# A change to a kernel

A Trainium2 kernel in raw Bass for eight cores. Each change is traced through the code before it is run; then its result is given, and at the end why.

## The inputs

From the reference program:

~~~python
D_MODEL = 1024
BATCH = 4
SEQ = 8192
DEPTH = 1
ATT_HEADS = 8
ATT_KV_HEADS = 2
ATT_HEAD_DIM = 64
WINDOW = 128
ATT_BLOCK = 128
RET_HEADS = 4
RET_QK_DIM = 64
RET_V_DIM = 128
RET_CHUNK = 128
ROT_BASE = 10000.0
ATT_WIDTH = ATT_HEADS * ATT_HEAD_DIM
ATT_KV_WIDTH = ATT_KV_HEADS * ATT_HEAD_DIM
RET_QK_WIDTH = RET_HEADS * RET_QK_DIM
RET_WIDTH = RET_HEADS * RET_V_DIM
MIX_WIDTH = ATT_WIDTH + RET_WIDTH
IN_SPLITS = (ATT_WIDTH, ATT_KV_WIDTH, ATT_KV_WIDTH, ATT_WIDTH,
             RET_QK_WIDTH, RET_QK_WIDTH, RET_WIDTH, RET_WIDTH)
IN_WIDTH = sum(IN_SPLITS)
RMS_EPS = 1e-6
GN_EPS = 1e-6
NEG_INF = -1e30
kernel_name = "hymba_swa_sink_retention_hybrid"
def setup_inputs(seed: int = 0) -> dict:
    key = jax.random.key(seed)
    ks = jax.random.split(key, 8)
    x = jax.random.normal(ks[0], (BATCH, SEQ, D_MODEL), jnp.float32)
    norm_g = 1.0 + 0.02 * jax.random.normal(ks[1], (DEPTH, D_MODEL), jnp.float32)
    w_in = jax.random.normal(ks[2], (DEPTH, D_MODEL, IN_WIDTH), jnp.float32) * D_MODEL ** -0.5
    att_sinks = 0.5 * jax.random.normal(ks[3], (DEPTH, ATT_HEADS), jnp.float32)
    ret_gn_g = 1.0 + 0.02 * jax.random.normal(ks[4], (DEPTH, RET_WIDTH), jnp.float32)
    w_out = jax.random.normal(ks[5], (DEPTH, MIX_WIDTH, D_MODEL), jnp.float32) * MIX_WIDTH ** -0.5
    final_g = 1.0 + 0.02 * jax.random.normal(ks[6], (D_MODEL,), jnp.float32)
    return {"x": x, "norm_g": norm_g, "w_in": w_in, "att_sinks": att_sinks,
            "ret_gn_g": ret_gn_g, "w_out": w_out, "final_g": final_g}
~~~

## The kernel

This version passes the check below. Parts that the changes do not touch are left out, as marked.

~~~python
import math
from contextlib import ExitStack
import numpy as np
import ml_dtypes
import concourse.bass as bass
import concourse.mybir as mybir
from concourse.bass_utils import run_bass_kernel_spmd
F32 = mybir.dt.float32
BF16 = mybir.dt.bfloat16
AF = mybir.ActivationFunctionType
ALU = mybir.AluOpType
AX = mybir.AxisListType
D = 1024
NCORES = 8
SEQ = 8192
HALF = SEQ // 2
CH = 128
RMS_EPS = 1e-6
GN_EPS = 1e-6
NEG = -30000.0
ATT_SCALE = 64 ** -0.5
SCHEDULE = True
SP_LEAD, TR_LEAD = 250, 120
NPE = 2
DEFAULT_OPTS = dict(
# ... lines 26 to 40 left out
G_BANKS = (3, 4, 5, 6)
A_RV, A_AK, A_AV, A_RQ, A_RK = 0, 512, 640, 768, 1024
B_AQ, B_AZ, B_RZ = 0, 512, 1024
WA = 1280
WB = 1536
WP = 1280
class Buf:
    __slots__ = ("name", "last_w", "readers", "excl", "owner")
    def __init__(self, name, excl=False):
        self.owner = None
        self.name = name
        self.last_w = None
        self.readers = []
        self.excl = excl
class Op:
    __slots__ = ("eng", "fn", "deps", "signals", "val", "queue", "inc", "wait_all", "idx", "cost", "t0", "t1",
                 "urg", "alts", "is_dma", "tag")
    def __init__(self, alts, queue, inc, wait_all, is_dma):
        self.alts = alts
        self.eng = next(iter(alts)) if len(alts) == 1 else None
# ... lines 61 to 73 left out
class Sched:
    ENGS = ("pe", "act", "dve", "pool", "sp")
    CROSS_CHUNK = ("kTa", "Vaug", "Sbfp", "S", "Mk", "const", "misc", "W", "wstage", "c", "junk", "tb", "gate", "qk")
    def __init__(self):
        self.cur_chunk = None
        self.streams = {e: [] for e in self.ENGS}
        self.queues = {}
        self.n_ops = 0
        self.cur_tag = 'init'
    def add(self, eng, fn=None, reads=(), writes=(), dmaq=None, wait_all=False, cost=None):
        if isinstance(eng, str):
            alts = {eng: fn}
        elif isinstance(eng, dict):
            alts = dict(eng)
        else:
            alts = {e: fn for e in eng}
        if dmaq is None:
            op = Op(alts, None, 1, False, False)
        else:
            op = Op(alts, dmaq, 16, wait_all, True)
        deps = []
        seen = set()
        is_pe = op.eng == "pe"
        def dep(o):
            if o is None or o is op or id(o) in seen:
                return
            if is_pe and o.eng == "pe" and not o.is_dma and dmaq is None:
                return
            seen.add(id(o))
            deps.append(o)
        for b in reads:
            dep(b.last_w)
            if b.excl:
                for r in b.readers:
                    if r.eng is None or op.eng is None or r.eng != op.eng:
                        dep(r)
        for b in writes:
            dep(b.last_w)
            for r in b.readers:
                dep(r)
        for b in reads:
            b.readers.append(op)
            if (b.owner is not None and self.cur_chunk is not None and b.owner != self.cur_chunk
                    and not b.name.startswith(self.CROSS_CHUNK)):
                raise AssertionError(f"slot {b.name} holds chunk {b.owner} but stage {self.cur_tag} of chunk "
                                     f"{self.cur_chunk} reads it")
        for b in writes:
            b.last_w = op
            b.readers = []
            b.owner = self.cur_chunk
        for o in deps:
            o.signals = True
        op.deps = deps
        if dmaq is not None:
            op.signals = True
        op.idx = self.n_ops
        op.tag = self.cur_tag
        if cost is not None:
            op.cost = dict(cost)
        self.n_ops += 1
        for e in alts:
            self.streams[e].append(op)
        return op
    def estimate_costs(self):
        class Rec:
            def __init__(self):
                self.name = None
                self.args = None
                self.kw = None
            def __getattr__(self, name):
                def f(*a, **kw):
                    self.name, self.args, self.kw = name, a, kw
                    return None
                return f
        def free_size(ap):
            n = 1
            for d in ap.shape[1:]:
                n *= d
            return n
# ... lines 153 to 194 left out
    def schedule(self, window=40, lat=0.2, dma_lat=4.5, urgency=True, bin_us=0.5, bias=None, bias_pre=None):
# ... lines 196 to 205 left out
        INF = 1 << 60
# ... lines 207 to 223 left out
        def ready_time(op):
            t = 0.0
            for d in op.deps:
                if d.t1 is None:
                    return None
                t = max(t, d.t1 + lat)
            return t
        BIN = self.bin_us
        while remaining:
            best = None
            cand = {}
            for e in self.ENGS:
# ... lines 236 to 246 left out
                while i < n and cnt < w:
# ... lines 248 to 258 left out
                    i += 1
            for fin, st, e, op in cand.values():
                key = (int(st / BIN), op.urg, st, op.idx)
                if best is None or key < best[0]:
                    best = (key, e, op, st)
            assert best is not None, "scheduler deadlock"
            _, e, op, st = best
            op.t0 = st
            op.eng = e
            op.fn = op.alts[e]
            if e == "sp":
                free_at[e] = st + op.cost[e]
                dma_free = max(st + 1.0, dma_free) + op.cost["dma"]
                op.t1 = dma_free + 1.0
            else:
                op.t1 = st + op.cost[e]
                free_at[e] = op.t1
            remaining -= 1
# ... lines 277 to 279 left out
    def finalize(self):
        self.totals = {}
        self.queues = {}
        for e in self.ENGS:
            for op in self.streams[e]:
                if op.eng is None:
                    op.eng = e
                    op.fn = op.alts[e]
                if op.eng != e:
                    continue
# ... lines 290 to 303 left out
    def emit(self, nc, block, sems, final_waits):
        engmap = {"pe": block.tensor, "act": block.scalar, "dve": block.vector,
                  "pool": block.gpsimd, "sp": block.sync}
        for eng in self.ENGS:
            stream = self.streams[eng]
            def body(e, stream=stream, eng=eng):
                waited = {}
                for op in stream:
# ... lines 312 to 316 left out
                    if op.signals:
                        ins.then_inc(sems[op.queue], op.inc)
                if eng == "sp":
                    for q in final_waits:
                        if self.totals.get(q, 0) > 0:
                            e.wait_ge(sems[q], self.totals[q])
            engmap[eng](body)
def build_program(NP, NM, opts=None):
    NT = NP + NM
    opts = dict(DEFAULT_OPTS, **(opts or {}))
    nc = bass.Bass("TRN2", target_bir_lowering=False)
    S = Sched()
    es = ExitStack()
    def dram(name, shape, dt, kind="ExternalInput"):
        return nc.dram_tensor(name, list(shape), dt, kind=kind).ap()
    x_d = dram("x_all", [NT * CH, D], F32)
    cs_d = dram("cs_pre", [128, NP * 64], F32)
    dk_d = dram("dk_pre", [128, NP * 4], F32)
    tab_d = dram("tabs", [NM * CH, 512], F32)
    wk_d = dram("w_k", [128, 8 * 256], F32)
    wr_d = dram("w_r", [8 * 128, 2 * WP], F32)
    wo_d = dram("w_o", [D, D], F32)
    g_d = dram("g_col", [128, 8], F32)
    fg_d = dram("fg_rep", [128, D], F32)
    gn_d = dram("gn_col", [128, 4], F32)
    snk_d = dram("sinks_rep", [128, 8], F32)
    msk_d = dram("masks", [128, 512], BF16)
    cz_d = dram("causal01", [128, 512], F32)
    cd_d = dram("cdtab", [128, 256], F32)
    idb_d = dram("ident_bf", [128, 128], BF16)
    out_d = dram("out", [NM * CH, D], F32, kind="ExternalOutput")
    def sb(name, shape, dt):
        return es.enter_context(nc.sbuf_tensor(name, list(shape), dt))
    Wa = sb("Wa", [128, 8, WA], BF16)
    Wb = sb("Wb", [128, 8, WB], BF16)
    Wo = sb("Wo", [128, 8, D], BF16)
    g_col = sb("g_col_s", [128, 8], F32)
    vmean = sb("vmean", [128, 4], F32)
    fg_rep = sb("fg_rep_s", [128, D], F32)
    gn_col = sb("gn_col_s", [128, 8], F32)
    sinks = sb("sinks_s", [128, 8], F32)
    negsinkmax = sb("negsinkmax", [128, 1], F32)
    masks = sb("masks_s", [128, 512], BF16)
    causal = sb("causal_s", [128, 512], F32)
    cdtab = sb("cdtab_s", [128, 256], F32)
    ident_bf = sb("ident_bf_s", [128, 128], BF16)
    chalf = sb("chalf", [128, 8], F32)
    neghalf = sb("neghalf", [128, 8], F32)
    cst = sb("cst", [128, 8], F32)
    sinkmax = sb("sinkmax", [128, 1], F32)
    ones_bf = sb("ones_bf", [128, 128], BF16)
    sinks2 = sb("sinks2", [128, 8], F32)
    b_const = Buf("const")
    b_Wa_k, b_Wa_rest, b_Wb, b_Wo = ([Buf(f"{n}{k}") for k in range(8)] for n in ("Wak", "War", "Wb", "Wo"))
    b_Wa = b_Wa_k + b_Wa_rest
    NST = 3
    wstage = [sb(f"wstage{i}", [128, WP], F32) for i in range(NST)]
    b_wstage = [Buf(f"wstage{i}") for i in range(NST)]
    def slots(name, n, shape, dt):
        return [sb(f"{name}{i}", shape, dt) for i in range(n)], [Buf(f"{name}{i}") for i in range(n)]
    NX = 7
    xs, b_xs = slots("xs", NX, [128, D], F32)
    NTB = 5
    tb_all = sb("tb", [128, NTB * 512], F32)
    tb = [tb_all[:, i * 512:(i + 1) * 512] for i in range(NTB)]
    b_tb = [Buf(f"tb{i}") for i in range(NTB)]
    junk = sb("junk", [128, D], BF16)
    b_junk = Buf("junk")
    stat, b_stat = slots("stat", 4, [128, 4], F32)
    hh, b_hh = slots("hh", 2, [128, D], BF16)
    hT, b_hT = slots("hT", 2, [128, D], BF16)
    aqT, b_aqT = slots("aqT", 2, [128, 512], BF16)
    NKV = 4
    kTa = [[sb(f"kTa{i}_{g}", [128, 128], BF16) for g in range(2)] for i in range(NKV)]
    b_kTa = [Buf(f"kTa{i}") for i in range(NKV)]
    Vaug, b_Vaug = slots("Vaug", NKV, [128, 2, 65], BF16)
    rotu, b_rotu = slots("rotu", 1, [128, 512], F32)
    rotw, b_rotw = slots("rotw", 1, [128, 512], F32)
    qkp_all = sb("qkp", [128, 2 * 1024 + 128], BF16)
    qkp = [qkp_all[:, i * 1024:(i + 1) * 1024] for i in range(2)]
    b_qk = [Buf(f"qk{i}") for i in range(2)]
    qkT, b_qkT = slots("qkT", 2, [128, 8, 128], BF16)
    rv, b_rv = slots("rv", 3, [128, 512], BF16)
    gate_all = sb("gate", [128, 2048], F32)
    gate = [gate_all[:, i * 1024:(i + 1) * 1024] for i in range(2)]
    b_gate = [Buf(f"gate{i}") for i in range(2)]
    dkt = sb("dkt", [128, NP * 4], F32)
    b_dkt = Buf("c_dkt")
    PT = [[sb(f"PT{i}_{u}", [128, 1024], BF16) for u in range(2)] for i in range(2)]
    b_PT = [[Buf(f"PT{i}_{u}") for u in range(2)] for i in range(2)]
    qk_pre = [PT[1][i // 2][:, (i % 2) * 512:(i % 2 + 1) * 512] for i in range(4)]
    b_qk_pre = [Buf(f"qkpre{i}") for i in range(4)]
    sqq, b_sqq = slots("sqq", 1, [128, 512], BF16)
    sqk, b_sqk = slots("sqk", 1, [128, 128], BF16)
    Mq, b_Mq = slots("Mq", 2, [128, 2], F32)
    Mk, b_Mk = slots("Mk", 3, [128, 2], F32)
    tmpc, b_tmpc = slots("tmpc", 2, [128, 8], F32)
    negC, b_negC = slots("negC", 2, [128, 2], F32)
    osq, b_osq = slots("osq", 1, [128, 512], F32)
    esk, b_esk = slots("esk", 2, [128, 8], F32)
    scD, b_scD = slots("scD", 2, [128, 512], BF16)
    Sst = sb("Sst", [128, 2, 128], F32)
    b_S = Buf("S")
    Sbf, b_Sbf = slots("Sbfp", 2, [128, 2, 128], BF16)
    den, b_den = slots("den", 2, [128, 16], F32)
    gns, b_gns = slots("gns", 2, [128, 12], F32)
    gg, b_gg = slots("gg", 1, [128, 512], F32)
    mix, b_mix = slots("mix", 2, [128, D], BF16)
    mixT, b_mixT = slots("mixT", 2, [128, D], BF16)
    yy, b_yy = slots("yy", 2, [128, D], F32)
    pre_slots = list(zip(hh + PT[0] + [mixT[0]] + mix + [mixT[1]], b_hh + b_PT[0] + [b_mixT[0]] + b_mix + [b_mixT[1]]))
    NHS = len(pre_slots)
    pre_slots = [pre_slots[(i - NP) % NHS] for i in range(NHS)]
    hh, b_hh = [a for a, _ in pre_slots], [b for _, b in pre_slots]
    def hx(c):
        return c % NHS if c < NP else (NP + (c - NP) % 2) % NHS
    Gbf, GT = yy[0][:].bitcast(BF16), yy[1][:].bitcast(BF16)
    b_Gbf, b_GT = b_yy
    stat2, b_stat2 = slots("stat2", 2, [128, 4], F32)
    ps_all = es.enter_context(nc.psum_tensor("ps", [128, 8 * 512], F32))
    banks = [ps_all[:, i * 512:(i + 1) * 512] for i in range(8)]
    b_bank = [Buf(f"bank{i}", excl=True) for i in range(8)]
    pools = {k: list(v) for k, v in opts["pools"].items()}
    rr = {"A": 0, "B": 0}
    def alloc(pool):
        lst = pools[pool]
        i = lst[rr[pool] % len(lst)]
        rr[pool] += 1
        return banks[i], b_bank[i]
    def alloc_pair(pool):
        lst = pools[pool]
        rr[pool] += rr[pool] % 2
        i = lst[rr[pool] % len(lst)]
        rr[pool] += 2
        return ps_all[:, i * 512:(i + 2) * 512], [b_bank[i], b_bank[i + 1]]
    qnames = ["pe", "act", "dve", "pool", "const", "constB", "cs0", "cs1", "dkt", "th0", "th1", "tm0", "tm1", "tq0", "tq1"]
    qnames += [f"ws{i}" for i in range(NST)]
    qnames += [f"xl{i}" for i in range(NX)] + [f"tl{i}" for i in range(5)] + [f"st{i}" for i in range(2)]
    sems = {q: es.enter_context(nc.semaphore(q)) for q in qnames}
    block = es.enter_context(nc.Block())
    def dma(eng_ap_out, eng_ap_in):
        return lambda e: e.dma_start(out=eng_ap_out, in_=eng_ap_in)
    def _flt(engines):
        if not opts["use_pool"]:
            e2 = tuple(x for x in engines if x != "pool")
            return e2 if e2 else engines
        return engines
    def cp(out, in_, engines=("act", "dve")):
        engines = _flt(engines)
        d = {}
        for en in engines:
            if en == "act":
                d[en] = lambda e: e.activation(out=out, in_=in_, func=AF.Copy)
            else:
                d[en] = lambda e: e.tensor_copy(out=out, in_=in_)
        return d
    def tt(out, in0, in1, op, engines=("dve", "pool")):
        engines = _flt(engines)
        return {en: (lambda e: e.tensor_tensor(out=out, in0=in0, in1=in1, op=op)) for en in engines}
    def scale_rows(out, in_, col, n, engines=("act", "dve", "pool")):
        engines = _flt(engines)
        d = {}
        for en in engines:
            if en == "act":
                d[en] = lambda e: e.activation(out=out, in_=in_, func=AF.Copy, scale=col)
            elif en == "dve":
                d[en] = lambda e: e.tensor_scalar(out=out, in0=in_, scalar1=col, scalar2=None, op0=ALU.mult)
            else:
                d[en] = lambda e: e.tensor_tensor(out=out, in0=in_, in1=col.to_broadcast([128, n]), op=ALU.mult)
        return d
    consts = [(ident_bf, idb_d), (g_col, g_d)]
    consts_late = [(gn_col[:, 0:4], gn_d), (sinks, snk_d), (cdtab, cd_d), (masks, msk_d), (causal, cz_d), (fg_rep, fg_d)]
    for t, d_ in consts:
        last_const = S.add("sp", dma(t[:, :], d_[:, :]), writes=[Buf("c")], dmaq="const", wait_all=True)
    b_const.last_w = last_const
    last_const.signals = True
    b_constB = Buf("constB")
    b_misc = Buf("misc")
    b_gnc, b_vmean = Buf("misc_gnc"), Buf("misc_vmean")
    S.add("pool", lambda e: e.memset(neghalf[:], -0.5), writes=[b_misc])
    S.add("pool", lambda e: e.memset(chalf[:], 0.5), writes=[b_misc])
    S.add("pool", lambda e: e.memset(cst[:, 0:1], -ATT_SCALE), writes=[b_misc])
    S.add("pool", lambda e: e.memset(cst[:, 1:2], -1.0), writes=[b_misc])
    S.add("pool", lambda e: e.memset(ones_bf[:], 1.0), writes=[b_misc])
    S.add("pool", lambda e: e.memset(cst[:, 2:3], -0.5 * ATT_SCALE), writes=[b_misc])
    def memset_all(t, val, buf, eng="pool"):
        S.add(eng, lambda e, t=t, val=val: e.memset(t[:], val), writes=[buf])
    for i in range(NKV):
        for g in range(2):
            memset_all(kTa[i][g], 0.0, b_kTa[i])
        memset_all(Vaug[i], 2.0, b_Vaug[i])
    S.add("pool", lambda e: e.memset(qkp_all[:], 0.0), writes=b_qk)
    memset_all(Sst, 0.0, b_S)
    def emit_late_consts():
        for t, d_ in consts_late:
            lc = S.add("sp", dma(t[:, :], d_[:, :]), writes=[Buf("c")], dmaq="constB", wait_all=True)
        b_constB.last_w = lc
        lc.signals = True
        S.add("dve", lambda e: e.tensor_scalar(out=sinks2[:], in0=sinks[:], scalar1=math.log(2.0), scalar2=None, op0=ALU.add),
              reads=[b_constB], writes=[b_misc])
        S.add("dve", lambda e: e.tensor_reduce(out=sinkmax[:], in_=sinks[:], axis=AX.X, op=ALU.max),
              reads=[b_constB], writes=[b_misc])
        S.add("dve", lambda e: e.tensor_scalar(out=negsinkmax[:], in0=sinkmax[:], scalar1=-1.0, scalar2=None,
                                               op0=ALU.mult),
              reads=[b_misc], writes=[b_misc])
        S.add("dve", lambda e: e.tensor_scalar(out=gn_col[:, 4:8], in0=gn_col[:, 0:4], scalar1=0.5, scalar2=None, op0=ALU.mult),
              reads=[b_constB], writes=[b_gnc])
    cast_rr = [0]
    def stage_slot():
        si = cast_rr[0] % NST
        cast_rr[0] += 1
        return wstage[si], b_wstage[si], f"ws{si}"
    def cast(dst, src, col, st_buf, b_dst, gn=False):
        n = dst.shape[-1]
        if col is None:
            alts = {"act": lambda e: e.activation(out=dst, in_=src, func=AF.Copy),
                    "pool": lambda e: e.tensor_copy(out=dst, in_=src)}
        else:
            alts = {"act": lambda e: e.activation(out=dst, in_=src, func=AF.Copy, scale=col),
                    "pool": lambda e: e.tensor_tensor(out=dst, in0=src, in1=col.to_broadcast([128, n]), op=ALU.mult)}
        if not gn:
            alts.pop("pool")
        S.add(alts, reads=[st_buf, b_const] + ([b_gnc] if gn else []), writes=[b_dst])
    def load_wk(half):
        st_t, b_st, q = stage_slot()
        S.add("sp", dma(st_t[:, 0:1024], wk_d[:, half * 1024:(half + 1) * 1024]), writes=[b_st], dmaq=q)
        for i in range(4):
            kb = half * 4 + i
            cast(Wa[:, kb, A_RK:WA], st_t[:, i * 256:(i + 1) * 256], g_col[:, kb:kb + 1], b_st, b_Wa_k[kb])
    def load_wr(kb, part):
        st_t, b_st, q = stage_slot()
        S.add("sp", dma(st_t[:, :], wr_d[kb * 128:(kb + 1) * 128, part * WP:(part + 1) * WP]), writes=[b_st], dmaq=q)
        col = g_col[:, kb:kb + 1]
        if part == 1:
            cast(Wb[:, kb, 256:WB], st_t[:, :], col, b_st, b_Wb[kb])
            return
        v = st_t[:, 0:512].rearrange("p (h e) -> p h e", h=4)
        S.add("dve", lambda e: e.tensor_reduce(out=vmean[:], in_=v, axis=AX.X, op=ALU.add),
              reads=[b_st], writes=[b_vmean])
        S.add("dve", lambda e: e.tensor_scalar(out=vmean[:], in0=vmean[:], scalar1=col,
                                               scalar2=1.0 / 128, op0=ALU.mult, op1=ALU.mult),
              reads=[b_vmean, b_const], writes=[b_vmean])
        S.add("dve", lambda e: e.scalar_tensor_tensor(
            out=Wa[:, kb, 0:512].rearrange("p (h e) -> p h e", h=4), in0=v, scalar=col,
            in1=vmean[:].unsqueeze(2).to_broadcast([128, 4, 128]), op0=ALU.mult, op1=ALU.subtract),
            reads=[b_st, b_vmean, b_const], writes=[b_Wa_rest[kb]])
        cast(Wa[:, kb, 512:1024], st_t[:, 512:1024], col, b_st, b_Wa_rest[kb])
        cast(Wb[:, kb, 0:256], st_t[:, 1024:1280], col, b_st, b_Wb[kb])
    def load_wo(kb):
        st_t, b_st, q = stage_slot()
        S.add("sp", dma(st_t[:, 0:D], wo_d[kb * 128:(kb + 1) * 128, :]), writes=[b_st], dmaq=q)
        cast(Wo[:, kb, :], st_t[:, 0:D], gn_col[:, kb:kb + 1] if kb >= 4 else None, b_st, b_Wo[kb], True)
    w_tasks = {}
    for i in range(16):
        w_tasks.setdefault(min(-4 + (30 * i) // 15, -4 + (i * (NP - 2)) // 15), []).append(
            lambda i=i: load_wr(i // 2, i % 2))
    for i in range(8):
        w_tasks.setdefault(NP - 6 + i, []).append(lambda i=i: load_wo(i))
    def is_main(c):
        return c >= NP
    def st_load(c):
        sx = c % NX
        S.add("sp", dma(xs[sx][:], x_d[c * CH:(c + 1) * CH, :]), writes=[b_xs[sx]], dmaq=f"xl{sx}")
    tb_order = [4, 0, 1, 2, 3]
    NPH = min(NP, 16)
    def load_cs(i):
        lo, hi = (0, NPH) if i == 0 else (16, NP)
        S.add("sp", dma(gate_all[:, lo * 64:hi * 64], cs_d[:, lo * 64:hi * 64]), writes=[b_gate[i]], dmaq=f"cs{i}")
    def st_gen(c):
        if c % 2:
            return
        sl = (c // 2) % 4
        for k in range(2):
            o = tb[sl][:, k * 256:(k + 1) * 256].rearrange("p (c h i) -> p c h i", c=2, h=4)
            cs = gate_all[:, c * 64:(c + 2) * 64].rearrange("p (c k i) -> p k c i", c=2, k=2)[:, k]
            dk = dkt[:, c * 4:(c + 2) * 4].rearrange("p (c h) -> p c h", c=2)
            S.add("pool", lambda e, o=o, cs=cs, dk=dk: e.tensor_tensor(
                out=o, in0=cs.unsqueeze(2).to_broadcast([128, 2, 4, 32]),
                in1=dk.unsqueeze(3).to_broadcast([128, 2, 4, 32]), op=ALU.mult),
                reads=[b_gate[c // 16], b_dkt], writes=[b_tb[sl]], cost={"pool": 0.65})
    def tbx(c):
        return tb_order[(c - NP) % NTB]
    def st_tload(c):
        if is_main(c):
            src, dst = tab_d[(c - NP) * CH:(c - NP + 1) * CH, :], tb[tbx(c)]
        else:
            st_gen(c)
            return
        S.add("sp", dma(dst, src), writes=[b_tb[tbx(c)]], dmaq=f"tl{tbx(c)}")
    def st_front(c):
        sx, st = c % NX, c % 4
        S.add("act", lambda e: e.activation(out=junk[:], in_=xs[sx][:], func=AF.Square,
                                            accum_out=stat[st][:, 0:1]),
              reads=[b_xs[sx]], writes=[b_junk, b_stat[st]])
        S.add("dve", lambda e: e.tensor_scalar(out=stat[st][:, 1:2], in0=stat[st][:, 0:1], scalar1=1.0 / D,
                                               scalar2=RMS_EPS, op0=ALU.mult, op1=ALU.add),
              reads=[b_stat[st]], writes=[b_stat[st]])
        S.add("pool", lambda e: e.tensor_tensor(out=stat[st][:, 2:3], in0=stat[st][:, 1:2],
                                                in1=neghalf[:, 0:1], op=ALU.pow),
              reads=[b_stat[st], b_misc], writes=[b_stat[st]])
        S.add(scale_rows(hh[hx(c)][:], xs[sx][:], stat[st][:, 2:3], D,
                         engines=(opts["hscale_main"] if is_main(c) else opts["hscale_pre"])),
              reads=[b_xs[sx], b_stat[st]], writes=[b_hh[hx(c)]])
    def dma_tr(out, in_, b_out, b_in, q):
        S.add("sp", lambda e: e.dma_start_transpose(out=out.rearrange("p (k t) -> p k t", k=8), in_=in_),
              reads=[b_in], writes=[b_out], dmaq=q, cost={"sp": 1.25, "dma": 4.0})
    def st_T(c):
        if c >= NP + NPE:
            dma_tr(hT[c % 2][:], hh[hx(c)][:], b_hT[c % 2], b_hh[hx(c)], f"th{c % 2}")
            return
        bank, bb = alloc("A")
        pb = bank.bitcast(BF16)
        for kb in range(8):
            S.add("pe", lambda e, kb=kb: e.transpose(pb[:, kb * 128:(kb + 1) * 128],
                                                     hh[hx(c)][:, kb * 128:(kb + 1) * 128], ident_bf[:]),
                  reads=[b_hh[hx(c)], b_const], writes=[bb])
        S.add(cp(hT[c % 2][:], pb[:, 0:1024]), reads=[bb], writes=[b_hT[c % 2]])
    def mm_tok(bank, bb, c0, W, b_W, w0, n, c):
        for kb in range(8):
            S.add("pe", lambda e, kb=kb: e.matmul(bank[:, c0:c0 + n], lhsT=hT[c % 2][:, kb * 128:(kb + 1) * 128],
                                                  rhs=W[:, kb, w0:w0 + n], start=(kb == 0), stop=(kb == 7)),
                  reads=[b_hT[c % 2]] + b_W, writes=[bb])
    def mm_feat(bank, bb, c0, W, b_W, w0, c):
        for kb in range(8):
            S.add("pe", lambda e, kb=kb: e.matmul(bank[:, c0:c0 + 128], lhsT=W[:, kb, w0:w0 + 128],
                                                  rhs=hT[c % 2][:, kb * 128:(kb + 1) * 128],
                                                  start=(kb == 0), stop=(kb == 7)),
                  reads=[b_hT[c % 2]] + b_W, writes=[bb])
    def ev_kv(c, bank, bb):
        sk = c % NKV
        for g in range(2):
            S.add(cp(kTa[sk][g][g * 64:(g + 1) * 64, :], bank[g * 64:(g + 1) * 64, 0:128]),
                  reads=[bb], writes=[b_kTa[sk]])
        S.add(cp(Vaug[sk][:, :, 0:64], bank[:, 128:256].rearrange("p (g d) -> p g d", g=2)),
              reads=[bb], writes=[b_Vaug[sk]])
    def ev_rot(c, bank, bb, nqk):
# ... lines 653 to 674 left out
        S.add("dve", lambda e: e.tensor_tensor(out=u, in0=src, in1=cC.unsqueeze(2).to_broadcast([128, ng, 2, 32]),
                                               op=ALU.mult),
              reads=[bb, b_tb[t3]], writes=[b_rotu[0]])
        S.add("dve", lambda e: e.tensor_tensor(out=w, in0=src, in1=cS.unsqueeze(2).to_broadcast([128, ng, 2, 32]),
                                               op=ALU.mult),
              reads=[bb, b_tb[t3]], writes=[b_rotw[0]])
        S.add(tt(oo[0], spl(u[:, :, 0, :]), spl(w[:, :, 1, :]), ALU.subtract),
# ... lines 682 to 684 left out
    def ev_rv(c, bank, bb, c0=0):
        S.add(cp(rv[c % 3][:], bank[:, c0:c0 + 512]), reads=[bb], writes=[b_rv[c % 3]])
    def norm_q(c, g):
        if g != 0:
            return
        small, bb = alloc("A")
        S.add("pe", lambda e: e.matmul(small[:, 0:512], lhsT=ones_bf[:], rhs=sqq[0][:], start=True, stop=True),
              reads=[b_sqq[0], b_misc], writes=[bb])
        S.add("dve", lambda e: e.tensor_reduce(out=Mq[c % 2][:, 0:1], in_=small[:, 0:512], axis=AX.X, op=ALU.max),
              reads=[bb], writes=[b_Mq[c % 2]])
    def norm_k(c):
        small, bb = alloc("A")
        S.add("pe", lambda e: e.matmul(small[:, 0:128], lhsT=ones_bf[:], rhs=sqk[0][:], start=True, stop=True),
              reads=[b_sqk[0], b_misc], writes=[bb])
        S.add("dve", lambda e: e.tensor_reduce(out=Mk[c % 3][:, 0:1], in_=small[:, 0:128], axis=AX.X, op=ALU.max),
              reads=[bb], writes=[b_Mk[c % 3]])
    def ev_sqk(c, bank, bb):
        S.add("act", lambda e: e.activation(out=sqk[0][:], in_=bank[:, 0:128], func=AF.Square),
              reads=[bb], writes=[b_sqk[0]])
    def shift_chain(c):
        s2 = c % 2
        T_ = tmpc[s2]
# ... lines 707 to 711 left out
        S.add("dve", lambda e: e.tensor_scalar(out=negC[s2][:, 0:1], in0=T_[:, 2:3], scalar1=cst[:, 2:3],
                                               scalar2=negsinkmax[:], op0=ALU.mult, op1=ALU.min),
              reads=[b_tmpc[s2], b_misc], writes=[b_negC[s2]])
        S.add("act", lambda e: e.activation(out=esk[s2][:], in_=sinks2[:], func=AF.Exp, bias=negC[s2][:, 0:1],
                                            scale=1.0),
              reads=[b_misc, b_negC[s2]], writes=[b_esk[s2]])
    pk_bank = [None]
# ... lines 719 to 721 left out
        bank, bb = pk_bank[0]
# ... lines 723 to 733 left out
        s2 = c % 2
# ... lines 735 to 769 left out
    def st_R(c):
        S.add("sp", lambda e: e.dma_start_transpose(out=qkT[c % 2][:], in_=qkp[c % 2]),
              reads=[b_qk[c % 2]], writes=[b_qkT[c % 2]], dmaq=f"tq{c % 2}", cost={"sp": 1.25, "dma": 4.0})
    def st_SC(c):
        s2 = c % 2
        m = c - NP
        sk_cur, sk_prev = c % NKV, (c - 1) % NKV
        for blk in range(2):
# ... lines 778 to 780 left out
            for g in range(2):
                if first:
                    S.add("pe", lambda e, bank=bank, g=g: e.matmul(bank[:, g * 512:(g + 1) * 512], lhsT=ident_bf[:],
                                                                   rhs=masks[:], start=True, stop=False),
                          reads=[b_const, b_constB], writes=[bb[g]])
                S.add("pe", lambda e, bank=bank, sk=sk, g=g, first=first: e.matmul(
                    bank[:, g * 512:(g + 1) * 512], lhsT=kTa[sk][g][:], rhs=aqT[s2][:], start=(not first), stop=True),
                    reads=[b_kTa[sk], b_aqT[s2]], writes=[bb[g]])
            S.add("act", lambda e, blk=blk, bank=bank: e.activation(out=PT[s2][blk][:], in_=bank, func=AF.Exp,
                                                                    bias=negC[s2][:, 0:1], scale=ATT_SCALE),
                  reads=bb + [b_negC[s2]], writes=[b_PT[s2][blk]] + (b_qk_pre if c == NP + 1 else []))
            if first:
# ... lines 793 to 797 left out
    def st_scT(c):
        s2 = c % 2
        bank, bb = alloc("B")
        for j in range(2):
            for r in range(2):
                q = r * 2 + j
                S.add("pe", lambda e, j=j, r=r, q=q: e.matmul(
                    bank[:, q * 128:(q + 1) * 128], lhsT=qkT[s2][:, r * 4 + 2 + j, :], rhs=qkT[s2][:, r * 4 + j, :],
                    start=True, stop=True), reads=[b_qkT[s2]], writes=[bb])
        S.add("dve", lambda e: e.tensor_tensor(out=scD[s2][:], in0=bank, in1=causal[:], op=ALU.mult),
              reads=[bb, b_constB], writes=[b_scD[s2]])
    def st_PV(c):
        s2 = c % 2
        sk_cur, sk_prev = c % NKV, (c - 1) % NKV
        pair, bb = alloc_pair("B")
# ... lines 813 to 828 left out
        ga = gate[s2][:, 0:512].rearrange("p (h d) -> p h d", h=8)
        S.add(tt(ga, ga, den[s2][:, 8:16].unsqueeze(2).to_broadcast([128, 8, 64]), ALU.mult),
              reads=[b_den[s2], b_gate[s2]], writes=[b_gate[s2]])
        S.add("dve", lambda e: e.tensor_tensor(
            out=mix[s2][:, 0:512].rearrange("p (g j d) -> p g j d", g=2, j=4), in0=v[:, :, :, 0:64],
            in1=gate[s2][:, 0:512].rearrange("p (g j d) -> p g j d", g=2, j=4), op=ALU.mult),
            reads=bb + [b_gate[s2]], writes=[b_mix[s2]])
    def st_KV(c):
        sn = (c + 1) % 2
        bank, bb = alloc("B")
# ... lines 839 to 845 left out
        for j in range(2):
            S.add("dve", lambda e, j=j: e.scalar_tensor_tensor(
                out=Sst[:, j, :], in0=Sst[:, j, :], scalar=cdtab[:, j * 128:j * 128 + 1], in1=bank[:, j * 128:(j + 1) * 128],
                op0=ALU.mult, op1=ALU.add), reads=[bb, b_S, b_constB], writes=[b_S])
        S.add(cp(Sbf[sn][:], Sst[:], ("act", "dve", "pool")), reads=[b_S], writes=[b_Sbf[sn]])
    def st_G(c):
        for j in range(2):
            for half in range(2):
                gi = G_BANKS[j * 2 + half]
                S.add("pe", lambda e, j=j, half=half, gi=gi: e.matmul(
                    banks[gi][:, 0:512], lhsT=qk_pre[(c // 2) % 4][:, (c % 2) * 256 + j * 128:(c % 2) * 256 + (j + 1) * 128],
                    rhs=hh[hx(c)][:, half * 512:(half + 1) * 512], start=(c == 0), stop=(c == NP - 1)),
                    reads=[b_hh[hx(c)], b_qk_pre[(c // 2) % 4]], writes=[b_bank[gi]])
        if c < NP - 1:
            return
        for i in range(4):
            S.add(cp(Gbf[:, i * 512:(i + 1) * 512], banks[G_BANKS[i]][:, 0:512]),
                  reads=[b_bank[G_BANKS[i]]], writes=[b_Gbf])
    def st_GT(c):
        for j in range(2):
            bank, bb = alloc("A")
            pb = bank.bitcast(BF16)
            for kb in range(8):
                S.add("pe", lambda e, kb=kb, j=j, pb=pb: e.transpose(
                    pb[:, kb * 128:(kb + 1) * 128], Gbf[:, j * 1024 + kb * 128:j * 1024 + (kb + 1) * 128], ident_bf[:]),
                    reads=[b_Gbf, b_const], writes=[bb])
            S.add(cp(GT[:, j * 1024:(j + 1) * 1024], pb[:, 0:1024]), reads=[bb], writes=[b_GT])
    def st_GF(c):
        bank, bb = alloc("A")
        for j in range(2):
            for kb in range(8):
                S.add("pe", lambda e, kb=kb, j=j: e.matmul(
                    bank[:, j * 256:(j + 1) * 256], lhsT=GT[:, j * 1024 + kb * 128:j * 1024 + (kb + 1) * 128],
                    rhs=Wa[:, kb, A_RV:A_RV + 512].rearrange("p (r j e) -> p j r e", r=2, j=2)[:, j],
                    start=(kb == 0), stop=(kb == 7)),
                    reads=[b_GT] + b_Wa_rest, writes=[bb])
        kv = bank.rearrange("p (j x) -> p j x", j=2)
        for r in range(2):
            S.add("dve", lambda e, r=r: e.tensor_copy(out=Sst[r * 64:(r + 1) * 64, :, :],
                                                      in_=kv[r * 64:(r + 1) * 64, :, r * 128:(r + 1) * 128]),
                  reads=[bb], writes=[b_S])
        S.add(cp(Sbf[NP % 2][:], Sst[:], ("act", "dve", "pool")), reads=[b_S], writes=[b_Sbf[NP % 2]])
    def st_OR(c):
        s2 = c % 2
        bank, bb = alloc("B")
        for j in range(2):
            for r in range(2):
                q = r * 2 + j
                S.add("pe", lambda e, q=q: e.matmul(
                    bank[:, q * 128:(q + 1) * 128], lhsT=scD[s2][:, q * 128:(q + 1) * 128],
                    rhs=rv[c % 3][:, q * 128:(q + 1) * 128],
                    start=True, stop=False), reads=[b_scD[s2], b_rv[c % 3]], writes=[bb])
                S.add("pe", lambda e, j=j, r=r, q=q: e.matmul(
                    bank[:, q * 128:(q + 1) * 128], lhsT=qkT[s2][:, r * 4 + j, :], rhs=Sbf[s2][:, j, :],
                    start=False, stop=True), reads=[b_qkT[s2], b_Sbf[s2]], writes=[bb])
        G = gns[s2]
        S.add("act", lambda e: e.activation(out=osq[0][:], in_=bank, func=AF.Square), reads=[bb], writes=[b_osq[0]])
        S.add("dve", lambda e: e.tensor_reduce(out=G[:, 0:4], in_=osq[0][:].rearrange("p (h e) -> p h e", h=4),
                                               axis=AX.X, op=ALU.add), reads=[b_osq[0]], writes=[b_gns[s2]])
        S.add("dve", lambda e: e.tensor_scalar(out=G[:, 4:8], in0=G[:, 0:4], scalar1=1.0 / 128, scalar2=GN_EPS,
                                               op0=ALU.mult, op1=ALU.add),
              reads=[b_gns[s2]], writes=[b_gns[s2]])
        S.add("pool", lambda e: e.tensor_tensor(out=G[:, 8:12], in0=G[:, 4:8], in1=neghalf[:, 0:4], op=ALU.pow),
              reads=[b_gns[s2], b_misc], writes=[b_gns[s2]])
        S.add("dve", lambda e: e.tensor_tensor(out=gg[0][:], in0=bank, in1=gate[s2][:, 512:1024], op=ALU.mult),
              reads=[bb, b_gate[s2]], writes=[b_gg[0]])
        S.add(tt(mix[s2][:, 512:1024].rearrange("p (h e) -> p h e", h=4), gg[0][:].rearrange("p (h e) -> p h e", h=4),
                 G[:, 8:12].unsqueeze(2).to_broadcast([128, 4, 128]), ALU.mult),
              reads=[b_gg[0], b_gns[s2]], writes=[b_mix[s2]])
    def st_M(c):
        s2 = c % 2
        dma_tr(mixT[s2][:], mix[s2][:], b_mixT[s2], b_mix[s2], f"tm{s2}")
    def st_O(c):
        s2, sx = c % 2, c % NX
        for half in range(2):
            bank, bb = alloc("A")
            for kb in range(8):
                S.add("pe", lambda e, kb=kb, bank=bank, half=half: e.matmul(
                    bank[:, 0:512], lhsT=mixT[s2][:, kb * 128:(kb + 1) * 128],
                    rhs=Wo[:, kb, half * 512:(half + 1) * 512], start=(kb == 0), stop=(kb == 7)),
                    reads=[b_mixT[s2]] + b_Wo, writes=[bb])
            S.add("dve", lambda e, bank=bank, half=half: e.tensor_tensor(
                out=yy[s2][:, half * 512:(half + 1) * 512], in0=bank[:, 0:512],
                in1=xs[sx][:, half * 512:(half + 1) * 512], op=ALU.add),
                reads=[bb, b_xs[sx]], writes=[b_yy[s2]])
        st = stat2[s2]
        S.add("act", lambda e: e.activation(out=junk[:], in_=yy[s2][:], func=AF.Square, accum_out=st[:, 0:1]),
              reads=[b_yy[s2]], writes=[b_junk, b_stat2[s2]])
        S.add("dve", lambda e: e.tensor_scalar(out=st[:, 1:2], in0=st[:, 0:1], scalar1=1.0 / D, scalar2=RMS_EPS,
                                               op0=ALU.mult, op1=ALU.add),
              reads=[b_stat2[s2]], writes=[b_stat2[s2]])
        S.add("pool", lambda e: e.tensor_tensor(out=st[:, 2:3], in0=st[:, 1:2], in1=neghalf[:, 0:1], op=ALU.pow),
              reads=[b_stat2[s2], b_misc], writes=[b_stat2[s2]])
        S.add("dve", lambda e: e.scalar_tensor_tensor(out=yy[s2][:], in0=yy[s2][:], scalar=st[:, 2:3], in1=fg_rep[:],
                                                      op0=ALU.mult, op1=ALU.mult),
              reads=[b_yy[s2], b_stat2[s2], b_constB], writes=[b_yy[s2]])
    def st_store(c):
        s2, m = c % 2, c - NP
        S.add("sp", dma(out_d[m * CH:(m + 1) * CH, :], yy[s2][:]), reads=[b_yy[s2]], dmaq=f"st{s2}")
    def run_stage(name, c):
        if c < 0 or c >= NT:
            return
        main = is_main(c)
        S.cur_tag = name + ('' if main else '_pre')
        S.cur_chunk = c
        if name == "load":
            st_load(c)
        elif name == "front":
            st_front(c)
        elif name == "T":
            st_T(c)
        elif name == "P":
            if main:
                st_P_main(c, 1)
            else:
                st_P_prefix(c)
        elif name == "P2":
            if main:
                st_P_main(c, 2)
        elif name == "tload":
            st_tload(c)
        elif name == "G":
            st_G(c)
        elif name == "GT":
            if c == NP - 1:
                st_GT(c)
        elif name == "GF":
            if c == NP - 1:
                st_GF(c)
        elif not main:
            return
        elif name == "KV":
            st_KV(c)
        elif name == "R":
            st_R(c)
        elif name == "SC":
            st_SC(c)
        elif name == "scT":
            st_scT(c)
        elif name == "PV":
            st_PV(c)
        elif name == "OR":
            st_OR(c)
        elif name == "M":
            st_M(c)
        elif name == "O":
            st_O(c)
        elif name == "store":
            st_store(c)
    order = opts["order"]
    t_first = min(o for n, o, m in order if o is not None)
    for t in range(t_first, NT + 5):
# ... lines 998 to 1000 left out
        if t == t_first + 2:
            load_cs(0)
            S.add("sp", dma(dkt[:, :], dk_d[:, :]), writes=[b_dkt], dmaq="dkt")
        if t == 2 and NP > 16:
            load_cs(1)
# ... lines 1006 to 1020 left out
        S.schedule(window=opts["window"], urgency=opts["urgency"], bin_us=opts["bin_us"], bias=opts["bias"], bias_pre=opts["bias_pre"])
        build_program.last_makespan = S.makespan
    S.finalize()
    S.emit(nc, block, sems, [f"st{i}" for i in range(2)])
    es.close()
    return nc
def _perm_ret_qk():
    idx = []
    for h in range(4):
        base = h * 64
        idx += [base + 2 * i for i in range(32)] + [base + 2 * i + 1 for i in range(32)]
    return np.array(idx)
def _head_order():
    return np.concatenate([np.arange(128) + 128 * (2 * j + r) for r in range(2) for j in range(2)])
def _prefix_tables(pos0_list):
    theta = (1.0 / (10000.0 ** np.linspace(0.0, 1.0, 32, dtype=np.float32))).astype(np.float32)
    gam = 1.0 - 2.0 ** (-5.0 - np.arange(4, dtype=np.float64))
    n_all = len(pos0_list)
    cs = np.zeros((128, n_all, 2, 32), np.float32)
    dk = np.zeros((128, n_all, 4), np.float32)
    for n, p0 in enumerate(pos0_list):
        pos = (p0 + np.arange(128)).astype(np.float32)
        ang = pos[:, None] * theta[None, :]
        cs[:, n, 0], cs[:, n, 1] = np.cos(ang), np.sin(ang)
        dk[:, n] = gam[None, :] ** ((n_all - 1 - n) * 128.0 + 127.0 - np.arange(128.0)[:, None]) / 8.0
    return cs.reshape(128, n_all * 64), dk.reshape(128, n_all * 4)
# ... lines 1047 to 1062 left out
def _static_consts():
# ... lines 1064 to 1067 left out
    t4 = lambda a: np.tile(a, (1, 4))
# ... lines 1069 to 1110 left out
def _shared(norm_g, w_in, att_sinks, ret_gn_g, w_out, final_g):
    sc = _static_consts()
    wk, wr, wo = _prep_weights(w_in, w_out)
    rep = lambda v: np.ascontiguousarray(np.broadcast_to(np.asarray(v, np.float32).reshape(1, -1), (128, np.asarray(v).size)))
    common = dict(w_k=wk, w_r=wr, w_o=wo, g_col=np.ascontiguousarray(np.asarray(norm_g, np.float32).reshape(8, 128).T), fg_rep=rep(final_g), gn_col=np.ascontiguousarray(np.asarray(ret_gn_g, np.float32).reshape(-1)[_head_order()].reshape(4, 128).T),
                  sinks_rep=rep(att_sinks), causal01=sc["causal"], cdtab=sc["cdtab"],
                  ident_bf=sc["ident"].astype(ml_dtypes.bfloat16))
    return dict(sc=sc, common=common)
_PROG = {}
def kernel(x, norm_g, w_in, att_sinks, ret_gn_g, w_out, final_g):
    x = np.asarray(x, np.float32)
    B = x.shape[0]
    NP = NM = HALF // CH
# ... lines 1124 to 1137 left out
~~~

## The check

Each version is built for the chip and then run in the instruction-level simulator with its race detector on. The run must end, and the outputs must be finite and agree with the reference within bounds. A version can fail by a data race, a semaphore race, a deadlock, NaN or inf, wrong values, a read of memory that it has not written, or a refusal by the build. The simulator fills memory that was never written with NaN and refuses most reads of bytes that still belong to an earlier tile.

## Change 1, to the kernel above

~~~diff
--- before.py
+++ after.py
@@ -375,12 +375,13 @@
     def slots(name, n, shape, dt):
         return [sb(f"{name}{i}", shape, dt) for i in range(n)], [Buf(f"{name}{i}") for i in range(n)]
     NX = 7
-    xs, b_xs = slots("xs", NX, [128, D], F32)
+    DE = D + 8
+    xs, b_xs = slots("xs", NX, [128, DE], F32)
     NTB = 5
     tb_all = sb("tb", [128, NTB * 512], F32)
     tb = [tb_all[:, i * 512:(i + 1) * 512] for i in range(NTB)]
     b_tb = [Buf(f"tb{i}") for i in range(NTB)]
-    junk = sb("junk", [128, D], BF16)
+    junk = sb("junk", [128, DE], BF16)
     b_junk = Buf("junk")
     stat, b_stat = slots("stat", 4, [128, 4], F32)
     hh, b_hh = slots("hh", 2, [128, D], BF16)
@@ -412,7 +413,7 @@
     Mk, b_Mk = slots("Mk", 3, [128, 2], F32)
     tmpc, b_tmpc = slots("tmpc", 2, [128, 8], F32)
     negC, b_negC = slots("negC", 2, [128, 2], F32)
-    osq, b_osq = slots("osq", 1, [128, 512], F32)
+    osq, b_osq = slots("osq", 1, [128, 4, 132], F32)
     esk, b_esk = slots("esk", 2, [128, 8], F32)
     scD, b_scD = slots("scD", 2, [128, 512], BF16)
     Sst = sb("Sst", [128, 2, 128], F32)
@@ -423,14 +424,14 @@
     gg, b_gg = slots("gg", 1, [128, 512], F32)
     mix, b_mix = slots("mix", 2, [128, D], BF16)
     mixT, b_mixT = slots("mixT", 2, [128, D], BF16)
-    yy, b_yy = slots("yy", 2, [128, D], F32)
+    yy, b_yy = slots("yy", 2, [128, DE], F32)
     pre_slots = list(zip(hh + PT[0] + [mixT[0]] + mix + [mixT[1]], b_hh + b_PT[0] + [b_mixT[0]] + b_mix + [b_mixT[1]]))
     NHS = len(pre_slots)
     pre_slots = [pre_slots[(i - NP) % NHS] for i in range(NHS)]
     hh, b_hh = [a for a, _ in pre_slots], [b for _, b in pre_slots]
     def hx(c):
         return c % NHS if c < NP else (NP + (c - NP) % 2) % NHS
-    Gbf, GT = yy[0][:].bitcast(BF16), yy[1][:].bitcast(BF16)
+    Gbf, GT = yy[0][:, 0:D].bitcast(BF16), yy[1][:, 0:D].bitcast(BF16)
     b_Gbf, b_GT = b_yy
     stat2, b_stat2 = slots("stat2", 2, [128, 4], F32)
     ps_all = es.enter_context(nc.psum_tensor("ps", [128, 8 * 512], F32))
@@ -492,6 +493,9 @@
     last_const.signals = True
     b_constB = Buf("constB")
     b_misc = Buf("misc")
+    b_fgs, b_gs = Buf("misc_fg"), Buf("const_g")
+    S.add("dve", lambda e: e.tensor_scalar(out=g_col[:, :], in0=g_col[:, :], scalar1=math.sqrt(D), scalar2=None,
+                                           op0=ALU.mult), reads=[b_const], writes=[b_gs])
     b_gnc, b_vmean = Buf("misc_gnc"), Buf("misc_vmean")
     S.add("pool", lambda e: e.memset(neghalf[:], -0.5), writes=[b_misc])
     S.add("pool", lambda e: e.memset(chalf[:], 0.5), writes=[b_misc])
@@ -506,6 +510,9 @@
             memset_all(kTa[i][g], 0.0, b_kTa[i])
         memset_all(Vaug[i], 2.0, b_Vaug[i])
     S.add("pool", lambda e: e.memset(qkp_all[:], 0.0), writes=b_qk)
+    for t, b in zip(xs + yy, b_xs + b_yy):
+        S.add("pool", lambda e, t=t: e.memset(t[:, D:D + 1], math.sqrt(D * RMS_EPS)), writes=[b])
+    S.add("pool", lambda e: e.memset(osq[0][:, :, 128:129], 128 * GN_EPS), writes=[b_osq[0]])
     memset_all(Sst, 0.0, b_S)
     def emit_late_consts():
         for t, d_ in consts_late:
@@ -519,8 +526,10 @@
         S.add("dve", lambda e: e.tensor_scalar(out=negsinkmax[:], in0=sinkmax[:], scalar1=-1.0, scalar2=None,
                                                op0=ALU.mult),
               reads=[b_misc], writes=[b_misc])
-        S.add("dve", lambda e: e.tensor_scalar(out=gn_col[:, 4:8], in0=gn_col[:, 0:4], scalar1=0.5, scalar2=None, op0=ALU.mult),
+        S.add("dve", lambda e: e.tensor_scalar(out=gn_col[:, 4:8], in0=gn_col[:, 0:4], scalar1=0.5 * math.sqrt(128.0), scalar2=None, op0=ALU.mult),
               reads=[b_constB], writes=[b_gnc])
+        S.add("act", lambda e: e.activation(out=fg_rep[:], in_=fg_rep[:], func=AF.Copy, scale=math.sqrt(D)),
+              reads=[b_constB], writes=[b_fgs])
     cast_rr = [0]
     def stage_slot():
         si = cast_rr[0] % NST
@@ -536,7 +545,7 @@
                     "pool": lambda e: e.tensor_tensor(out=dst, in0=src, in1=col.to_broadcast([128, n]), op=ALU.mult)}
         if not gn:
             alts.pop("pool")
-        S.add(alts, reads=[st_buf, b_const] + ([b_gnc] if gn else []), writes=[b_dst])
+        S.add(alts, reads=[st_buf, b_gs] + ([b_gnc] if gn else []), writes=[b_dst])
     def load_wk(half):
         st_t, b_st, q = stage_slot()
         S.add("sp", dma(st_t[:, 0:1024], wk_d[:, half * 1024:(half + 1) * 1024]), writes=[b_st], dmaq=q)
@@ -555,11 +564,11 @@
               reads=[b_st], writes=[b_vmean])
         S.add("dve", lambda e: e.tensor_scalar(out=vmean[:], in0=vmean[:], scalar1=col,
                                                scalar2=1.0 / 128, op0=ALU.mult, op1=ALU.mult),
-              reads=[b_vmean, b_const], writes=[b_vmean])
+              reads=[b_vmean, b_gs], writes=[b_vmean])
         S.add("dve", lambda e: e.scalar_tensor_tensor(
             out=Wa[:, kb, 0:512].rearrange("p (h e) -> p h e", h=4), in0=v, scalar=col,
             in1=vmean[:].unsqueeze(2).to_broadcast([128, 4, 128]), op0=ALU.mult, op1=ALU.subtract),
-            reads=[b_st, b_vmean, b_const], writes=[b_Wa_rest[kb]])
+            reads=[b_st, b_vmean, b_gs], writes=[b_Wa_rest[kb]])
         cast(Wa[:, kb, 512:1024], st_t[:, 512:1024], col, b_st, b_Wa_rest[kb])
         cast(Wb[:, kb, 0:256], st_t[:, 1024:1280], col, b_st, b_Wb[kb])
     def load_wo(kb):
@@ -576,7 +585,7 @@
         return c >= NP
     def st_load(c):
         sx = c % NX
-        S.add("sp", dma(xs[sx][:], x_d[c * CH:(c + 1) * CH, :]), writes=[b_xs[sx]], dmaq=f"xl{sx}")
+        S.add("sp", dma(xs[sx][:, 0:D], x_d[c * CH:(c + 1) * CH, :]), writes=[b_xs[sx]], dmaq=f"xl{sx}")
     tb_order = [4, 0, 1, 2, 3]
     NPH = min(NP, 16)
     def load_cs(i):
@@ -605,16 +614,13 @@
         S.add("sp", dma(dst, src), writes=[b_tb[tbx(c)]], dmaq=f"tl{tbx(c)}")
     def st_front(c):
         sx, st = c % NX, c % 4
-        S.add("act", lambda e: e.activation(out=junk[:], in_=xs[sx][:], func=AF.Square,
+        S.add("act", lambda e: e.activation(out=junk[:, 0:D + 1], in_=xs[sx][:, 0:D + 1], func=AF.Square,
                                             accum_out=stat[st][:, 0:1]),
               reads=[b_xs[sx]], writes=[b_junk, b_stat[st]])
-        S.add("dve", lambda e: e.tensor_scalar(out=stat[st][:, 1:2], in0=stat[st][:, 0:1], scalar1=1.0 / D,
-                                               scalar2=RMS_EPS, op0=ALU.mult, op1=ALU.add),
-              reads=[b_stat[st]], writes=[b_stat[st]])
-        S.add("pool", lambda e: e.tensor_tensor(out=stat[st][:, 2:3], in0=stat[st][:, 1:2],
+        S.add("pool", lambda e: e.tensor_tensor(out=stat[st][:, 2:3], in0=stat[st][:, 0:1],
                                                 in1=neghalf[:, 0:1], op=ALU.pow),
               reads=[b_stat[st], b_misc], writes=[b_stat[st]])
-        S.add(scale_rows(hh[hx(c)][:], xs[sx][:], stat[st][:, 2:3], D,
+        S.add(scale_rows(hh[hx(c)][:], xs[sx][:, 0:D], stat[st][:, 2:3], D,
                          engines=(opts["hscale_main"] if is_main(c) else opts["hscale_pre"])),
               reads=[b_xs[sx], b_stat[st]], writes=[b_hh[hx(c)]])
     def dma_tr(out, in_, b_out, b_in, q):
@@ -899,13 +905,10 @@
                     bank[:, q * 128:(q + 1) * 128], lhsT=qkT[s2][:, r * 4 + j, :], rhs=Sbf[s2][:, j, :],
                     start=False, stop=True), reads=[b_qkT[s2], b_Sbf[s2]], writes=[bb])
         G = gns[s2]
-        S.add("act", lambda e: e.activation(out=osq[0][:], in_=bank, func=AF.Square), reads=[bb], writes=[b_osq[0]])
-        S.add("dve", lambda e: e.tensor_reduce(out=G[:, 0:4], in_=osq[0][:].rearrange("p (h e) -> p h e", h=4),
+        S.add("act", lambda e: e.activation(out=osq[0][:, :, 0:128], in_=bank.rearrange("p (h e) -> p h e", h=4), func=AF.Square), reads=[bb], writes=[b_osq[0]])
+        S.add("dve", lambda e: e.tensor_reduce(out=G[:, 0:4], in_=osq[0][:, :, 0:129],
                                                axis=AX.X, op=ALU.add), reads=[b_osq[0]], writes=[b_gns[s2]])
-        S.add("dve", lambda e: e.tensor_scalar(out=G[:, 4:8], in0=G[:, 0:4], scalar1=1.0 / 128, scalar2=GN_EPS,
-                                               op0=ALU.mult, op1=ALU.add),
-              reads=[b_gns[s2]], writes=[b_gns[s2]])
-        S.add("pool", lambda e: e.tensor_tensor(out=G[:, 8:12], in0=G[:, 4:8], in1=neghalf[:, 0:4], op=ALU.pow),
+        S.add("pool", lambda e: e.tensor_tensor(out=G[:, 8:12], in0=G[:, 0:4], in1=neghalf[:, 0:4], op=ALU.pow),
               reads=[b_gns[s2], b_misc], writes=[b_gns[s2]])
         S.add("dve", lambda e: e.tensor_tensor(out=gg[0][:], in0=bank, in1=gate[s2][:, 512:1024], op=ALU.mult),
               reads=[bb, b_gate[s2]], writes=[b_gg[0]])
@@ -929,19 +932,16 @@
                 in1=xs[sx][:, half * 512:(half + 1) * 512], op=ALU.add),
                 reads=[bb, b_xs[sx]], writes=[b_yy[s2]])
         st = stat2[s2]
-        S.add("act", lambda e: e.activation(out=junk[:], in_=yy[s2][:], func=AF.Square, accum_out=st[:, 0:1]),
+        S.add("act", lambda e: e.activation(out=junk[:, 0:D + 1], in_=yy[s2][:, 0:D + 1], func=AF.Square, accum_out=st[:, 0:1]),
               reads=[b_yy[s2]], writes=[b_junk, b_stat2[s2]])
-        S.add("dve", lambda e: e.tensor_scalar(out=st[:, 1:2], in0=st[:, 0:1], scalar1=1.0 / D, scalar2=RMS_EPS,
-                                               op0=ALU.mult, op1=ALU.add),
-              reads=[b_stat2[s2]], writes=[b_stat2[s2]])
-        S.add("pool", lambda e: e.tensor_tensor(out=st[:, 2:3], in0=st[:, 1:2], in1=neghalf[:, 0:1], op=ALU.pow),
+        S.add("pool", lambda e: e.tensor_tensor(out=st[:, 2:3], in0=st[:, 0:1], in1=neghalf[:, 0:1], op=ALU.pow),
               reads=[b_stat2[s2], b_misc], writes=[b_stat2[s2]])
-        S.add("dve", lambda e: e.scalar_tensor_tensor(out=yy[s2][:], in0=yy[s2][:], scalar=st[:, 2:3], in1=fg_rep[:],
+        S.add("dve", lambda e: e.scalar_tensor_tensor(out=yy[s2][:, 0:D], in0=yy[s2][:, 0:D], scalar=st[:, 2:3], in1=fg_rep[:],
                                                       op0=ALU.mult, op1=ALU.mult),
-              reads=[b_yy[s2], b_stat2[s2], b_constB], writes=[b_yy[s2]])
+              reads=[b_yy[s2], b_stat2[s2], b_fgs], writes=[b_yy[s2]])
     def st_store(c):
         s2, m = c % 2, c - NP
-        S.add("sp", dma(out_d[m * CH:(m + 1) * CH, :], yy[s2][:]), reads=[b_yy[s2]], dmaq=f"st{s2}")
+        S.add("sp", dma(out_d[m * CH:(m + 1) * CH, :], yy[s2][:, 0:D]), reads=[b_yy[s2]], dmaq=f"st{s2}")
     def run_stage(name, c):
         if c < 0 or c >= NT:
             return
~~~

### Trace

1. The diff, hunk by hunk.
 - `xs` (7 slots) and `junk` widen from 1024 to `DE = 1032` columns.
 - `osq` becomes `[128, 4, 132]`.
 - `yy` widens to 1032; `Gbf`, `GT` become bitcasts of `yy[..][:, 0:D]`.
 - New Bufs `b_fgs`, `b_gs`; a DVE op multiplies `g_col` in place by 32.
 - Pool memsets put `sqrt(D*RMS_EPS)` in column 1024 of every `xs` and `yy`, and `128*GN_EPS` in column 128 of each `osq` head.
 - `gn_col[:, 4:8]` gains `sqrt(128)`; an ACT op multiplies `fg_rep` in place by 32 under `b_fgs`.
 - `cast` and two DVE ops of `load_wr` read `b_gs` instead of `b_const`.
 - `st_load` and `st_store` use columns 0:1024.
 - `st_front`, `st_OR`, `st_O` lose the DVE divide-and-add and sum one more column.

2. Arithmetic of the input norm. The old factor is (s/1024 + 1e-6)^-0.5 = 32·(s + 1024e-6)^-0.5. The pad is sqrt(0.001024) = 0.032, whose square is 0.001024. `Square` over `xs[sx][:, 0:D + 1]` therefore accumulates s + 0.001024, and Pool raises it to -0.5. `hh` is 32 times smaller, and `g_col` is 32 times larger. Is there a consumer of `hh` that does not meet a weight scaled by `g_col`? Main chunks use `hT` in `mm_tok`/`mm_feat` against `Wa`, `Wb`, both cast with `col`. In the prefix, `st_G` forms `qk_pre`ᵀ·`hh`, and `st_GF` later multiplies by `Wa[:, kb, A_RV:...]`, which carries the 32. `vmean` is scaled by the same `col` as the term it is subtracted from. Every printed path balances.

3. Arithmetic of the other two norms. In `st_OR`, (s/128 + eps)^-0.5 = sqrt(128)·(s + 128 eps)^-0.5. The `osq` pad is added after squaring by `tensor_reduce`, so it must be 128·eps itself, and it is. The missing sqrt(128) sits in `gn_col[:, 4:8]`, which `load_wo` applies for kb = 4..7, exactly the rows fed by `mix[:, 512:1024]`. In `st_O` the 32 is in `fg_rep`, used once by the last `scalar_tensor_tensor`. The `yy` pad is squared, so it rightly takes the square root. The values agree up to rounding; the smaller bf16 `hh`, G and `mix` keep their relative precision.

4. Who writes `g_col`, and is it doubled or read unscaled? The DVE op has `reads=[b_const], writes=[b_gs]` and runs once, outside any loop. The DMA on `const` has `wait_all=True`, and `b_const.last_w = last_const`. Readers: `load_wk` through `cast`, `load_wr` through `cast` and its two DVE ops, all with `b_gs`. The first `load_wr` op, the reduce, does not take `col`. Dropping `b_const` there is covered, since the `b_gs` writer itself waited on it. `add` drops same-engine dependencies only for PE, so a DVE reader also keeps its edge. Closed by `reads=[st_buf, b_gs]` and `reads=[b_st, b_vmean, b_gs]`.

5. Is `fg_rep` scaled before `st_O` uses it? The ACT op reads `b_constB`, set just above it to the last late DMA with `wait_all`; `fg_rep` is in that list. `st_O` reads `b_fgs`. The call of `emit_late_consts` is left out, but the old read of `b_constB` needed it equally early. The names `misc_fg` and `const_g` start with entries of `CROSS_CHUNK`, so the slot-owner assertion does not fire.

6. Does column 1024 of `xs` survive, and is it written before the first read? Chunk 0: the memset sets `b_xs[0].last_w`; `st_load(0)` writes `b_xs[0]`, so SP waits for Pool; ACT waits for that DMA. The order memset, load, square is transitive through semaphores. Chunk 7 reuses slot 0: the DMA writes only 0:1024, so the pad stays. The last chunk, 63, takes slot 0 likewise. Closed by `xs[sx][:, 0:D]` in the load.

7. `yy` doubles as `Gbf`/`GT`. Could the G copies wipe the pad? `yy[0][:, 0:D].bitcast(BF16)` is 2048 bf16 columns with a row stride of 2064. `st_G` writes four blocks of 512, ending at 2048; `st_GT` writes j = 0, 1 of 1024, ending at 2048. Column 1024 in fp32 is bf16 2048 and 2049, outside. Bitcasting a column slice is already exercised by `bank.bitcast(BF16)`. The copies write `b_Gbf`, which is `b_yy[0]`, so they follow the memset. The final in-place scaling and the store also stop at `D`. The pad is never overwritten.

8. `osq`: the ACT writes `[:, :, 0:128]` from `bank.rearrange("p (h e) -> p h e", h=4)`, shapes [128,4,128] on both sides. DVE reads `[:, :, 0:129]`, giving [128,4]. Columns 129:132 are unwritten and unread. The memset precedes the first ACT write under `b_osq[0]`, and each later ACT write waits for the previous reduce. Likewise `xs`, `yy` columns 1025:1032 and their `junk` counterparts are never read.

9. Removed DVE ops and their waits. In `st_front`, Pool now reads `stat[:, 0:1]`, last written by ACT; `b_stat[st]` in `reads` gives that edge, and column 1 has no printed reader. `st_O` is the same with `b_stat2`. In `st_OR`, Pool reads `G[:, 0:4]` from the DVE reduce through `b_gns`. The pow operands are SBUF, so Pool is not sent to PSUM. The `bank` read by the new ACT form is ACT on PSUM, guarded by `bb`.

10. Legality and precision. ACT squares 1025 elements; the accumulator, per the Trainium skill's page on ScalarE activation tables, adds the fp32 results, so the bf16 `junk` does not round the sum. Growth is 7·32 + 16 + 64 + 64 = 368 bytes a partition. The printed tensors sum to about 199,280 bytes of roughly 212,992 usable by the Trainium skill's SBUF page, so space is not tight.

11. Deadlock: added memsets wait for nothing but earlier writers of fresh Bufs, and the loads follow them, so no cycle forms. `schedule`, `finalize` and `emit` are partly left out; the added ops use the same `S.add` forms.

12. Weighing: no fault found. The riskiest access is the pad column of `yy`, shared with `Gbf`/`GT`; `yy[0][:, 0:D].bitcast(BF16)` and the 0:`D` final write keep it intact. The forecast is a pass.

Verdict before the run: it passes the check (chance of passing: 90 in 100).

### Result

The version passed the check. It also gave the right result on a Trainium2 chip.

## Why change 1 passed

A near version read memory that it had not written, or went out of bounds:

~~~text
RuntimeError: Attempt to read data for sbuf tensor xs0 (id: 28) accessed memory that's partially uninitialized
~~~

From that version to this one:

~~~diff
--- before.py
+++ after.py
@@ -511,4 +511,7 @@
         memset_all(Vaug[i], 2.0, b_Vaug[i])
     S.add("pool", lambda e: e.memset(qkp_all[:], 0.0), writes=b_qk)
+    for t, b in zip(xs + yy, b_xs + b_yy):
+        S.add("pool", lambda e, t=t: e.memset(t[:, D:D + 1], math.sqrt(D * RMS_EPS)), writes=[b])
+    S.add("pool", lambda e: e.memset(osq[0][:, :, 128:129], 128 * GN_EPS), writes=[b_osq[0]])
     memset_all(Sst, 0.0, b_S)
     def emit_late_consts():
~~~

Most at risk is the column added to each sum. `st_front` squares `xs[sx][:, 0:D + 1]`, 1025 columns, while `st_load` fills only `xs[sx][:, 0:D]`. Column 1024 has one writer: the Pool memset `e.memset(t[:, D:D + 1], math.sqrt(D * RMS_EPS))`, run over `xs + yy`. It writes under `b_xs`, so the first load of each slot waits for it and the ACT square waits for that load. Later loads stop before column 1024, so one memset per slot is enough.

The near version lacks this loop and the `osq` memset. Its message names `xs0` as partially uninitialized. The added loop writes only column 1024 of `xs0`, and with it the run passes, so the unwritten bytes are that column. The message names no instruction; the `Square` of `st_front` is the only printed read of `xs` past column 1023. `yy` and `osq` would have lacked their pads too, but the run stopped at `xs0`, so those reads are not run.

The pads also carry the right values: 0.032 squares to 1024·1e-6, and `128 * GN_EPS` enters after the squaring. `Gbf` and `GT` take `[:, 0:D]` of `yy`, so they end before its pad. The rule about unwritten memory is the check's, confirmed by the message; the order comes from the code's `Buf` dependencies.

The trace in hindsight. The forecast was right, and step 6 decided it: memset, then load, then square, with the load stopping at `D`. Steps 7 and 8 did the same for `yy` and `osq`. The space total in step 10, 199,280 bytes, and the growth of 368 recount correctly.

Step 4 is loosely worded at "Dropping `b_const` there": placed after the reduce, it reads as said of that op, which had and keeps `reads=[b_st]`; the swap to `b_gs` is in the two DVE ops after it and in `cast`. The conclusion stands.

Steps 5 and 11 rested partly on left-out lines, the call of `emit_late_consts` and the bodies of `schedule`, `finalize` and `emit`. The pass settles these for the simulator, and the separate chip run gave the right result.

To carry over. When a constant is folded into a reduction by widening its input by one column, check that this column is written before the first read and that every later writer or alias of the slot stops short of it. Check also whether the constant enters before or after the squaring.
